# A change to a kernel

A Trainium2 kernel in raw Bass. Each change is traced through the code before it is run; then its result is given, and at the end why.

## The inputs

From the reference program:

~~~python
D_MODEL = 1024
BATCH = 1
SEQ = 256
DEPTH = 2
CHUNK = 64
PLE_DIM = 256
N_A_LAYERS = DEPTH // 2
N_B_LAYERS = DEPTH - N_A_LAYERS
N_DENSE = (DEPTH + 1) // 2
N_MOE = DEPTH // 2
RET_HEADS = 4
RET_QK_DIM = D_MODEL // RET_HEADS
RET_V_DIM = 2 * RET_QK_DIM
RET_QK_WIDTH = RET_HEADS * RET_QK_DIM
RET_V_WIDTH = RET_HEADS * RET_V_DIM
ROPE_BASE = 10000.0
ATT_HEADS = 16
ATT_HEAD_DIM = D_MODEL // ATT_HEADS
ATT_WIDTH = ATT_HEADS * ATT_HEAD_DIM
LEFT_CHUNKS = 8
BAND = (LEFT_CHUNKS + 1) * CHUNK
REL_CLIP = 256
N_REL = REL_CLIP + CHUNK
D_FF_DENSE = 2816
N_EXPERTS = 8
TOP_K = 2
D_FF_EXPERT = 3584
EPS = 1e-6
HEAD_DIM = 64
N_SB = 6
N_DSA = 6
N_IDX = 8
IDX_DIM = 64
TOPK_MAX = 256
N_HG = 4
HG_DK = 128
HG_DV = 64
D_FF = 4 * D_MODEL
ROPE_THETA = 500000.0
ROT_DIM = HEAD_DIM // 4
Q_BLOCK = 128
HG_CHUNK = 64
F_MIN = 1e-12
NEG = -1e30
W_SB = N_SB * HEAD_DIM
W_DSA = N_DSA * HEAD_DIM
W_HF = N_HG * HG_DK
W_HV = N_HG * HG_DV
IDX_SCALE = (IDX_DIM * N_IDX) ** -0.5
def setup_inputs(seed=0):
    out = dict(first_inputs(seed))
    for name, value in second_inputs(seed + 1).items():
        if name != "x":
            out[name + "_2"] = value
    return out
def setup_inputs(seed=0):
    import zlib
    import numpy as np
    out = dict(_drawn_inputs(seed))
    spreads = {}
    factors = {'norm_mix_2': 4.253,
     'qn_dsa_2': 8.0,
     'kn_dsa_2': 8.0,
     'hgrn_lb_2': 8.0,
     'hgrn_onorm_2': 8.0,
     'norm_mlp_2': 3.416}
    for name, (base, spread) in spreads.items():
        noise = np.random.default_rng([zlib.crc32(name.encode()), seed]).standard_normal(out[name].shape)
        drawn = base * np.exp(spread * noise) if base else spread * noise
        out[name] = __import__('jax').numpy.asarray(drawn.astype(out[name].dtype))
    for name, factor in factors.items():
        out[name] = (out[name] * factor).astype(out[name].dtype)
    return out
~~~

## The kernel

This version passes the check below. Parts that the changes do not touch are left out, as marked.

~~~python
from contextlib import ExitStack
import numpy as np
import concourse.bass as bass
from concourse import mybir
F32 = mybir.dt.float32
F32R = mybir.dt.float32r
I32 = mybir.dt.int32
U8 = mybir.dt.uint8
U32 = mybir.dt.uint32
ALU = mybir.AluOpType
ACT = mybir.ActivationFunctionType
AX = mybir.AxisListType
P = 128
S, D = 256, 1024
TT, KD = S // P, D // P
# ... lines 16 to 31 left out
CAP = 128
# ... lines 33 to 35 left out
RING = 5
HIGHS = 3
# ... lines 38 to 65 left out
    half = DK_R // 2
# ... lines 67 to 87 left out
class Ledger:
# ... lines 89 to 91 left out
    def up(self, sem, n=1):
        self.count[sem] = self.count.get(sem, 0) + n
        return n
    def at(self, sem, less=0):
        value = self.count.get(sem, 0) - less + (CREDIT if sem in self.m.credited else 0)
        if self.turn is not None and sem in self.per:
# ... lines 98 to 100 left out
    def next(self, sem, n=1):
# ... lines 102 to 107 left out
        for sem, n in per.items():
# ... lines 109 to 112 left out
    def leave(self, whole=True):
        for sem, n in self.per.items():
            assert not whole or self.count[sem] == self.began[sem] + n, (sem, self.count[sem], n)
        self.turn, self.per = None, {}
class TensorSide(Ledger):
    def __init__(self, pe, m):
        super().__init__(m)
        self.pe, self.read, self.unreturned, self.returned = pe, 0, 0, m.slabs_read
# ... lines 121 to 123 left out
    def room(self, ring, after=0):
        return self.given(ring.full, self.count.get(ring.full, 0) + after - 1)
    def bank(self, ring, after=0):
        return self.m.ps[:, ring.banks[(self.count.get(ring.full, 0) + after) % 2], :]
    def emptied(self, ring, less=0):
# ... lines 129 to 137 left out
    def split_products(self, out, a, b, start, stop):
        first = self.mm(out, a[0], b[0], start, False)
        self.mm(out, a[1], b[0], False, False)
        return first, self.mm(out, a[0], b[1], False, stop)
    def mm(self, out, lhsT, rhs, start=True, stop=True):
        return self.pe.matmul(out, lhsT, rhs, start=start, stop=stop, skip_group_check=True)
    def done_with(self, n=1):
        self.unreturned += n
    def give_back(self, ins):
        if self.unreturned:
            ins.then_inc(self.returned, self.up(self.returned, self.unreturned))
            self.unreturned = 0
class Slab:
# ... lines 151 to 153 left out
    def shaped(self, slot):
        return slot[:, 0:self.chunks * self.width].rearrange("p (k n) -> p k n", k=self.chunks)
    def loads(self, slot):
        return [(self.shaped(slot), self.source)]
class JoinedSlab(Slab):
    def __init__(self, name, w, row, chunks, groups):
        self.parts = [Slab(name, w, row, chunks, col, n) for col, n in groups]
        self.name, self.chunks, self.width = name, chunks, sum(n for _, n in groups)
    def loads(self, slot):
        out, at, view = [], 0, self.shaped(slot)
        for part in self.parts:
# ... lines 165 to 174 left out
def rows(name, w, first, n):
    return [Slab(name, w, (first + c) * P, min(2, n - c), 0, D) for c in range(0, n, 2)]
def mlp_slabs(name, up, down, steps):
    out = []
    for s in range(steps + 1):
        if s < steps:
            for k, w in enumerate(up):
# ... lines 182 to 185 left out
def weight_stream(w):
# ... lines 187 to 199 left out
    values = [wide("a.v", w["w_kv"], D + g * 512) for g in range(2)]
# ... lines 201 to 206 left out
    for l in range(LAYERS2):
# ... lines 208 to 219 left out
        out += rows("2.sb", w["w_br_sb_2"][l], 0, 3)
# ... lines 221 to 226 left out
def landings(stream):
    return [16 * sum(len(slab.parts) if isinstance(slab, JoinedSlab) else 1 for slab in stream[n % RING:n + 1:RING])
# ... lines 229 to 250 left out
def place(nc, ctx):
    m = Machine()
    sb = lambda name, shape, dt=F32: ctx.enter_context(nc.sbuf_tensor(name, shape, dt))
    m.twins = {}
    def split_sb(name, shape):
        view = sb(name, shape)[tuple(slice(None) for _ in shape)]
        size = 4 * int(np.prod(shape[1:]))
        m.twins[name] = nc.alloc_sbuf_tensor_at(name + "_rounded", shape, F32R, offset=nc.sbuf_base - size)
# ... lines 259 to 265 stand in the diff
    m.gain = sb("gain", [P, G_ROWS])
    m.router = sb("router", [P, KD, EXPERTS])
    m.norm_final = sb("norm_final_all", [P, D])
    m.qn = sb("qn", [P, LAYERS2, DH])
    m.kn = sb("kn", [P, LAYERS2, DH])
    m.onorm = sb("onorm", [P, LAYERS2, DH])
    m.small = sb("small", [P, 192])
    m.plan = sb("plan", [1, ITEMS + 2], I32)
    m.ring = split_sb("ring", [P, RING, SLAB])
    m.high = split_sb("high", [P, HIGHS, SLAB])
    m.arena = split_sb("arena", [P, ARENA])
# ... lines 277 to 284 left out
    m.bias_clear = sem("bias_clear")
    m.p_in0 = sem("p_in0")
    m.p_in1 = sem("p_in1")
    m.vector_step = sem("vector_step")
    m.scalar_step = sem("scalar_step")
# ... lines 290 to 295 stand in the diff
    m.a_drained = sem("a_drained")
    m.v_full = sem("v_full")
    m.v_drained = sem("v_drained")
    m.acc_full = sem("acc_full")
    m.acc_drained = sem("acc_drained")
# ... lines 301 to 358 left out
    m.mv = PsumRing(m.m_v_full, m.m_v_drained, (6, 7))
    m.my = PsumRing(m.m_y_full, m.m_y_drained, (2, 3))
    m.n = PsumRing(m.n_full, m.n_drained, (2, 3))
    m.nv = PsumRing(m.n_full, m.n_drained, (6, 7))
    m.junk = m.xn
    m.eps = m.small[:, 191:192]
    m.diag = m.xn[:, :, 0:P]
    m.late_sum, m.late_root = m.small[:, 70:72], m.small[:, 68:70]
    m.late_rstd, m.late_square = m.small[:, 64:66], m.small[:, 66:68]
    m.row_diag = m.xn[:, 1, 0:2 * P].rearrange("p (t n) -> p t n", t=TT)
    m.rows = m.xn[:, 1, 2 * P:4 * P]
# ... lines 370 to 391 left out
    m.e_gate = a.take(TT, D)
# ... lines 393 to 395 left out
    m.a_q, m.a_k, m.a_v = a.take(KD, S), a.take(KD, S), a.take(TT, D)
# ... lines 397 to 404 left out
    m.pick = a.take(TT, CAP)
    m.pickg = a.take(TT, CAP)
    m.pickT = a.take(TT, P)
    m.xg, m.xg_high, m.xg_low = a.take(KD, CAP), a.take(KD, CAP), a.take(KD, CAP)
    m.m_s = a.take(STEP_MOE)
    m.m_h_low, m.m_h_high = a.take(4, CAP), a.take(4, CAP)
    m.y_high = a.take(D)
    m.y_low = m.xg.rearrange("p c n -> p (c n)")
    m.seat = a.take(TT, ITEMS + 1)
# ... lines 414 to 481 left out
def scalar_norm(act, L, m, casts=1, turned=True, ahead=(0, 0)):
    act.activation(m.small[:, 185:186], m.eps, ACT.Sqrt)
    for t in range(TT):
# ... lines 485 to 488 left out
        act.activation(m.small[:, 32 + t:33 + t], m.small[:, t:t + 1], ACT.Sqrt, bias=m.eps, scale=1.0 / D).then_inc(
# ... lines 490 to 493 left out
    for t in range(TT if casts else 0):
        if ahead[t]:
            scalar_split(act, L, m, ahead[t])
        for half in range(2):
            act.wait_ge(m.n.drained, L.next(m.n.drained))
            for x, high in outs:
                at = (slice(None), slice(4 * half, 4 * half + 4), slice(t * P, (t + 1) * P))
                act.activation(as_rounded(m, high[at]), x[at], ACT.Copy).then_inc(m.cast, L.up(m.cast))
# ... lines 502 to 506 left out
def vector_norm(dve, L, m, outs, keep=False, lows=(None, None)):
# ... lines 508 to 512 left out
    for t in range(TT):
        for half in range(2):
# ... lines 515 to 520 left out
        if not keep:
            for half in range(2):
                dve.wait_ge(m.cast, L.count.get(m.cast, 0) + (2 * t + half) * len(outs) + 1)
                _, x, high = outs[0]
                dve.tensor_tensor(as_rounded(m, x[at(t, half)]), x[at(t, half)], as_rounded(m, high[at(t, half)]),
                                  ALU.subtract).then_inc(m.parted, L.up(m.parted))
# ... lines 527 to 530 left out
    for _, x, high in outs[1:]:
        dve.wait_ge(m.cast, L.at(m.cast))
        for t in range(TT):
            for half in range(2):
                dve.tensor_tensor(as_rounded(m, x[at(t, half)]), x[at(t, half)], as_rounded(m, high[at(t, half)]),
                                  ALU.subtract).then_inc(m.parted, L.up(m.parted))
def tensor_norm_tile(pe, L, m, t, keep=False):
    pe.wait_ge(m.xn_ready, L.next(m.xn_ready))
    for half in range(2):
        pe.wait_ge(m.n.drained, L.room(m.n))
        bank = L.bank(m.n)
# ... lines 542 to 555 left out
        bank = m.ps[:, 0, :]
    else:
        pe.wait_ge(ring.drained, L.room(ring))
        bank = L.bank(ring)
# ... lines 560 to 567 left out
    bank = L.bank(m.nv)
    for c in range(4):
        k = 4 * half + c
        ins = pe.transpose(bank[:, c * P:(c + 1) * P], m.h[:, t, k * P:(k + 1) * P], m.ident)
# ... lines 572 to 579 left out
    for half in range(2):
# ... lines 581 to 606 left out
        ins = dve.scalar_tensor_tensor(part, m.ps[:, 2 * t + half, :], m.late_square[:, t:t + 1], part, ALU.mult, ALU.add)
    else:
        ins = dve.tensor_tensor(part, part, m.ps[:, 2 * t + half, :], ALU.add)
# ... lines 610 to 612 left out
    bank = L.filled(m.nv).rearrange("p (c n) -> p c n", c=4)
    g = m.gain[:, gain + 4 * half:gain + 4 * half + 4].unsqueeze(2).broadcast_to([P, 4, P])
    dve.tensor_tensor(m.xT[part_of(half, t)], bank, g, ALU.mult).then_inc(m.n.drained, L.up(m.n.drained))
def vector_part_low(dve, L, m, half, t):
    dve.wait_ge(m.cast, L.next(m.cast))
    at = part_of(half, t)
    dve.tensor_tensor(as_rounded(m, m.xT[at]), m.xT[at], as_rounded(m, m.xT_high[at]), ALU.subtract).then_inc(
# ... lines 620 to 623 left out
def vector_halves_into(dve, L, m, gain, late=False):
# ... lines 625 to 643 left out
        ins = dve.tensor_scalar(m.row_diag[:, t, :], m.ident, m.late_rstd[:, t:t + 1], None, ALU.mult)
# ... lines 645 to 648 left out
    bank = L.bank(m.v)
    for t in range(TT):
        ins = L.mm(bank[:, t * P:(t + 1) * P], m.c("ones"), m.row_diag[:, t, :])
# ... lines 652 to 657 left out
    bank = L.filled(m.v)
    dve.tensor_copy(m.rows, bank[:, 0:S]).then_inc(m.v.drained, L.up(m.v.drained))
    dve.wait_ge(m.v.drained, L.at(m.v.drained))
def scalar_part_high(act, L, m, half, t):
    act.wait_ge(m.n.drained, L.next(m.n.drained))
    at = part_of(half, t)
    act.activation(as_rounded(m, m.xT_high[at]), m.xT[at], ACT.Copy).then_inc(m.cast, L.up(m.cast))
def scalar_late_root(act, L, m, t):
# ... lines 666 to 669 left out
    act.activation(m.late_root[:, t:t + 1], m.late_sum[:, t:t + 1], ACT.Sqrt, bias=m.eps, scale=1.0 / D).then_inc(
        m.norm_roots, L.up(m.norm_roots))
def scalar_halves_into(act, L, m):
    for half, t in BY_HALF:
# ... lines 674 to 678 left out
        for half in range(2):
# ... lines 680 to 683 left out
        for half in range(2):
            vector_part_scaled(dve, L, m, half, t, gain)
        for half in range(2):
# ... lines 687 to 692 left out
        for half in range(2):
            tensor_turned_part(pe, L, m, half, t)
def tensor_norm(pe, L, m, keep=False):
# ... lines 696 to 698 left out
def scalar_split(act, L, m, used=1):
    L.used += used
    while L.rounded < min(L.used + AHEAD, L.limit):
# ... lines 702 to 706 left out
        act.activation(as_rounded(m, m.highs[n % HIGHS][:, 0:size]), m.slots[n % RING][:, 0:size],
                       ACT.Copy).then_inc(m.rounded, 1)
        L.rounded += 1
def vector_lows(dve, L, m, used=1):
    L.used += used
    while L.rounded < min(L.used + AHEAD, L.limit):
        n, slab = L.rounded, m.stream[L.rounded]
        size = slab.chunks * slab.width
        slot = m.slots[n % RING][:, 0:size]
        dve.wait_ge(m.rounded, n + 1)
        dve.tensor_tensor(as_rounded(m, slot), slot,
                          as_rounded(m, m.highs[n % HIGHS][:, 0:size]), ALU.subtract).then_inc(
            m.slabs_split, 1)
        L.rounded += 1
def vector_split(dve, L, m, x, high):
    dve.tensor_copy(as_rounded(m, high), x).then_inc(m.vector_step, L.up(m.vector_step))
    dve.wait_ge(m.vector_step, L.at(m.vector_step))
    dve.tensor_tensor(as_rounded(m, x), x, as_rounded(m, high), ALU.subtract).then_inc(m.parted, L.up(m.parted))
def as_rounded(m, view):
    return bass.AP(tensor=m.twins[view.tensor.name], offset=view.offset, ap=view.ap)
def parts(m, x, high):
    return as_rounded(m, high), as_rounded(m, x)
# ... lines 729 to 732 left out
    bank = L.bank(ring)
# ... lines 734 to 744 left out
    bank = L.bank(ring)
    for k in range(KD):
        first, ins = L.split_products(bank[:, 0:S], [p[:, k, f * P:(f + 1) * P] for p in w],
                                      [p[:, k, :] for p in x], k == 0, k == KD - 1)
# ... lines 749 to 759 left out
        bank = L.bank(ring)
# ... lines 761 to 774 left out
    for half in range(2):
# ... lines 776 to 795 left out
        bank = L.bank(ring)
# ... lines 797 to 810 left out
    bank = L.bank(ring)
# ... lines 812 to 817 left out
        first, ins = L.split_products(bank[:, 0:n], [p[:, k, t * P:(t + 1) * P] for p in x],
                                      [p[:, k % 4, :] for p in w[k // 4]], k == 0, k == KD - 1)
# ... lines 820 to 830 left out
        first, ins = L.split_products(banks[t][:, 0:n], [p[:, k, t * P:(t + 1) * P] for p in x],
                                      [p[:, k % 4, :] for p in w[half]], k == 0, k == KD - 1)
# ... lines 833 to 841 left out
    for half in range(2):
# ... lines 843 to 853 left out
def tensor_rows(pe, L, m, name, x, chunks, first, last, by_tile=False):
# ... lines 855 to 875 left out
        for half in range(2):
# ... lines 877 to 886 left out
def tensor_out(pe, L, m, name, x, chunk, n, by_tile=False):
# ... lines 888 to 905 left out
    bank = L.filled(m.v)
    dve.tensor_copy(m.gain[:, 0:G_ROWS], bank[:, 0:G_ROWS]).then_inc(m.v.drained, L.up(m.v.drained))
    dve.wait_ge(m.v.drained, L.at(m.v.drained))
def vector_constants(dve, L, m):
# ... lines 910 to 920 left out
    for k, (out, quarter) in enumerate(((m.sin, 0.0), (m.cos, 0.25))):
# ... lines 922 to 925 left out
        dve.tensor_scalar(turns, t, magic, None, ALU.subtract).then_inc(m.vector_step, L.up(m.vector_step))
# ... lines 927 to 946 left out
    bank = L.bank(m.v)
    pe.transpose(bank[:, 0:G_ROWS], m.r_rows[0:G_ROWS, :], m.ident[0:G_ROWS, 0:G_ROWS]).then_inc(
        m.v.full, L.up(m.v.full))
def tensor_head_values(pe, L, m, h):
    v = lambda j: m.r_v[:, j, h * DV_R:(h + 1) * DV_R]
    for t in range(TT):
        pe.wait_ge(m.v.drained, L.room(m.v))
        bank = L.bank(m.v)
        if t == 0:
            L.mm(bank, m.r_s[:, h, 0:P], v(0)).then_inc(m.v.full, L.up(m.v.full))
        else:
            L.give_back(L.mm(bank, m.r_s[:, h, P:S], v(0), True, False))
            L.mm(bank, m.r_s[:, h, S:S + P], v(1), False, True).then_inc(m.v.full, L.up(m.v.full))
# ... lines 960 to 962 left out
        bank = L.bank(m.v)
# ... lines 964 to 991 left out
        bank = L.bank(m.v)
# ... lines 993 to 1015 left out
def scalar_retention(act, L, m):
    def gate(g, t):
        act.wait_ge(m.a.full, L.next(m.a.full))
        bank = L.filled(m.a)
# ... lines 1020 to 1028 left out
    for g in range(4):
        scalar_split(act, L, m, 2)
        for t in range(TT):
            act.wait_ge(m.a.full, L.next(m.a.full))
            bank = L.filled(m.a)
            act.activation(m.r_v[:, t, g * 512:(g + 1) * 512], bank, ACT.Copy).then_inc(m.a.drained, L.up(m.a.drained))
# ... lines 1035 to 1056 left out
        bank = L.filled(m.v)
# ... lines 1058 to 1065 left out
        bank = L.filled(m.v).rearrange("p (c n) -> p c n", c=4)
# ... lines 1067 to 1081 left out
        bank = L.filled(m.v).rearrange("p (c n) -> p c n", c=2)
# ... lines 1083 to 1096 left out
        bank = L.filled(m.v)
# ... lines 1098 to 1116 left out
    bank = L.bank(ring)
    for half in range(2):
# ... lines 1119 to 1128 left out
def tensor_mlp(pe, L, m, name, steps, gated, sums=None, turned=False):
# ... lines 1130 to 1156 left out
        bank = L.filled(m.a)
# ... lines 1158 to 1167 left out
def vector_mlp(dve, L, m, steps, gated, gain=None):
    for s in range(steps):
# ... lines 1170 to 1186 left out
        dve.tensor_copy(as_rounded(m, high), x).then_inc(m.hidden, L.up(m.hidden))
        dve.wait_ge(m.hidden, L.at(m.hidden))
        dve.tensor_tensor(as_rounded(m, x), x, as_rounded(m, high), ALU.subtract).then_inc(m.parted, L.up(m.parted))
# ... lines 1190 to 1200 left out
        for half, t in BY_HALF:
# ... lines 1202 to 1207 left out
    bank = L.bank(m.v)
# ... lines 1209 to 1251 left out
    bank = L.filled(m.v)
# ... lines 1253 to 1272 left out
def tensor_scores(pe, L, m, q, k, ring):
    pe.wait_ge(ring.drained, L.room(ring))
    bank = L.bank(ring)
    L.give_back(L.mm(bank[:, TILE_KEYS[0]], q[:, 0:P], k[:, 0:P]))
    L.mm(bank[:, TILE_KEYS[1]], q[:, P:S], k[:, 0:S]).then_inc(ring.full, L.up(ring.full))
def tensor_stick_scores(pe, L, m, h):
# ... lines 1279 to 1281 left out
    bank = L.bank(m.a)
# ... lines 1283 to 1285 left out
    L.mm(bank[:, 2 * P:3 * P], m.ident, m.c("neg_strict"), False, True).then_inc(m.a.full, L.up(m.a.full))
def tensor_turn_probs(pe, L, m, p):
    pe.wait_ge(m.a.drained, L.room(m.a))
    bank = L.bank(m.a)
    for b in range(3):
        ins = pe.transpose(bank[:, b * P:(b + 1) * P], p[:, b * P:(b + 1) * P], m.ident)
# ... lines 1292 to 1295 left out
def tensor_values(pe, L, m, h, v, pT):
    pe.wait_ge(m.a.drained, L.room(m.a))
    bank = L.bank(m.a)
    rows = slice(DH * (h % 2), DH * (h % 2) + DH)
    L.mm(bank[rows, 0:S], v(0), pT[:, 0:S], True, False)
    L.mm(bank[rows, P:S], v(1), pT[:, S:S + P], False, True).then_inc(m.a.full, L.up(m.a.full))
# ... lines 1302 to 1305 left out
        ins = act.activation(p[:, at], s[:, at], ACT.Exp,
                             bias=m.small[:, 84 + 2 * (h % 2) + t:85 + 2 * (h % 2) + t],
                             accum_out=m.small[:, 88 + 2 * (h % 2) + t:89 + 2 * (h % 2) + t])
# ... lines 1309 to 1316 left out
def scalar_turned_probs(act, L, m, pT):
    act.wait_ge(m.a.full, L.next(m.a.full))
    bank = L.filled(m.a)
    act.activation(pT, bank[:, 0:384], ACT.Copy).then_inc(m.a.drained, L.up(m.a.drained))
def scalar_head_out(act, L, m, h, out):
    act.wait_ge(m.a.full, L.next(m.a.full))
    bank = L.filled(m.a)
    rows = slice(DH * (h % 2), DH * (h % 2) + DH)
    act.activation(out[rows, :], bank[rows, 0:S], ACT.Copy).then_inc(m.a.drained, L.up(m.a.drained))
def vector_head_logits(dve, L, m, h, s, bias, scale):
    dve.wait_ge(m.v.full, L.next(m.v.full))
    bank = L.filled(m.v)
# ... lines 1329 to 1331 left out
        ins = dve.tensor_tensor_reduce(out=s[:, TILE_KEYS[t]], in0=bank[:, TILE_KEYS[t]],
                                       in1=bias(h, t), scale=scale, scalar=-3e38, op0=ALU.add,
                                       op1=ALU.max, accum_out=top[:, t:t + 1])
# ... lines 1335 to 1345 left out
        ins = dve.tensor_scalar(at, at, part[:, t:t + 1], None, ALU.mult)
# ... lines 1347 to 1411 left out
def scalar_band(act, L, m):
    def evict(out, scale=1.0):
        act.wait_ge(m.a.full, L.next(m.a.full))
        bank = L.filled(m.a)
        act.activation(out, bank[:, 0:out.shape[-1]], ACT.Copy, scale=scale).then_inc(m.a.drained, L.up(m.a.drained))
# ... lines 1417 to 1508 left out
class ExpertRun:
# ... lines 1510 to 1515 left out
        g, kind, half = slab
        return g // STEPS_MOE * ITEM_SLABS + ITEM_ORDER.index((g % STEPS_MOE, kind, half))
    def slot(self, pos):
# ... lines 1519 to 1531 left out
def expert_source(w, e, slab):
    g, kind, half = slab
    s = g % STEPS_MOE
    if kind == "down":
        row, chunks, col, width = s * STEP_MOE + half * 256, 2, 0, D
# ... lines 1537 to 1539 left out
def slot_order(m):
# ... lines 1541 to 1544 left out
    return places + [(None, slot) for slot in m.arena_slots]
def sync_experts(sp, m):
    fixed = ExpertRun(m, 0, FIXED)
    for pos, slab in enumerate(fixed.flat):
# ... lines 1549 to 1555 left out
        sp.dma_start(shaped_slab(slab[1], fixed.slot(pos)), expert_source(m.w, slice(e, e + 1), slab)).then_inc(
# ... lines 1557 to 1559 left out
    with sp.Fori(FIXED, n) as item:
        e = sp.value_load(m.plan[0:1, bass.ds(item, 1)], min_val=0, max_val=EXPERTS - 1)
        run = ExpertRun(m, item, 1)
        for pos, slab in enumerate(run.flat):
            sp.wait_ge(m.m_read, item * ITEM_SLABS + (pos - MRING + 1))
            sp.dma_start(shaped_slab(slab[1], run.slot(pos)), expert_source(m.w, bass.ds(e, 1), slab)).then_inc(
                m.m_landed[pos % MRING], 16)
    last = sp.value_load(m.plan[0:1, ITEMS + 1:ITEMS + 2], min_val=EXPERTS - 1, max_val=ITEMS - 1)
    for k in range(RING):
        n_slab = m.before_experts + k
        slab, slot = m.stream[n_slab], n_slab % RING
        index = [place is m.slots[slot] for _, place in fixed.places].index(True)
        sp.wait_ge(m.m_read, last * ITEM_SLABS + (ITEM_SLABS + index - MRING + 1))
        for to, source in slab.loads(m.slots[slot]):
            sp.dma_start(to, source).then_inc(m.landed[slot], 16)
    held = [place is m.arena_slots[2] for _, place in fixed.places].index(True)
    sp.wait_ge(m.m_read, last * ITEM_SLABS + (ITEM_SLABS + held - MRING + 1))
    sync_embedding(sp, m, 1)
def items_of(eng, m):
    eng.wait_ge(m.plan_ready, 1)
# ... lines 1580 to 1593 stand in the diff
                L.give_back(ins)
def tensor_scatter(pe, L, m, t):
    for b in (2 * t, 2 * t + 1):
        pe.wait_ge(m.my.drained, L.room(m.my))
        bank = L.bank(m.my)
        chosen, at = as_rounded(m, m.pickT[:, b // 2, :]), slice((b % 2) * 512, (b % 2 + 1) * 512)
        L.give_back(L.mm(bank, chosen, as_rounded(m, m.y_high[:, at]), True, False))
        L.mm(bank, chosen, as_rounded(m, m.y_low[:, at]), False, True).then_inc(m.my.full, L.up(m.my.full))
def tensor_experts(pe, L, m):
# ... lines 1603 to 1605 left out
    bank = L.bank(m.v)
    for t in range(TT):
        for k in range(KD):
            ins = L.mm(bank[:, 8 * t:8 * t + 8], m.xT[:, k, t * P:(t + 1) * P], m.router[:, k, :], k == 0, k == KD - 1)
            if t and k == KD - 1:
                ins.then_inc(m.v.full, L.up(m.v.full))
            else:
                L.give_back(ins)
# ... lines 1614 to 1616 left out
    bank = L.bank(m.v)
    L.mm(bank[:, 0:8], m.c("upto"), m.chosen[:, 0, :])
    L.mm(bank[:, 8:16], m.c("ones"), m.chosen[:, 0, :], True, False)
    L.mm(bank[:, 8:16], m.c("upto"), m.chosen[:, 1, :], False, True)
    L.mm(bank[:, 16:24], m.c("ones"), m.chosen[:, 0, :], True, False)
    L.mm(bank[:, 16:24], m.c("ones"), m.chosen[:, 1, :], False, True).then_inc(m.v.full, L.up(m.v.full))
# ... lines 1623 to 1625 left out
    L.returned = m.m_read
    tensor_items(pe, L, m, ExpertRun(m, 0, FIXED))
    items = items_of(pe, m)
    per = {m.ma.full: 8, m.mv.full: 8, m.my.full: 12}
# ... lines 1630 to 1639 left out
    for half in range(2):
        tensor_scatter(pe, L, m, half)
    L.leave(False)
    L.returned = m.slabs_read
    pe.wait_ge(m.ma.drained, items * 8 + CREDIT)
    pe.wait_ge(m.mv.drained, items * 8 + CREDIT)
    pe.wait_ge(m.my.drained, items * 12 + CREDIT)
def tensor_expert_products(pe, L, m, run, slab, outs, x, start, stop):
    _, kind, half = slab
    pos = run.position(slab)
    low = shaped_slab(kind, run.slot(pos))
    pe.wait_ge(m.m_split, run.first * ITEM_SLABS + (pos + 1))
    w = parts(m, low, shaped_slab(kind, run.high(pos)))
    chunks = low.shape[1]
    for c in range(chunks):
        for n, out in enumerate(outs):
# ... lines 1656 to 1659 left out
            L.give_back(first)
# ... lines 1661 to 1664 left out
def tensor_expert_up(pe, L, m, run, g, kind, ring):
    x = (as_rounded(m, m.xg_high), as_rounded(m, m.xg_low))
    pe.wait_ge(ring.drained, L.room(ring))
    bank = L.bank(ring)
    for half in range(2):
        ins = tensor_expert_products(pe, L, m, run, (g, kind, half), [bank], x, half == 0, half == 1)
    ins.then_inc(ring.full, L.up(ring.full))
def tensor_expert_turn(pe, L, m):
    pe.wait_ge(m.mv.drained, L.emptied(m.mv))
    pe.wait_ge(m.my.drained, L.room(m.my))
    bank = L.bank(m.my)
    for c in range(4):
        ins = pe.transpose(bank[:, c * P:(c + 1) * P], m.m_s[:, c * P:(c + 1) * P], m.ident)
        if c == 3:
            ins.then_inc(m.my.full, L.up(m.my.full))
        else:
            L.give_back(ins)
    return L.emptied(m.my)
def tensor_expert_down(pe, L, m, run, g, turned):
    hidden = (as_rounded(m, m.m_h_high), as_rounded(m, m.m_h_low))
    item, s = (g - 1) // STEPS_MOE, (g - 1) % STEPS_MOE
    pe.wait_ge(m.my.drained, turned)
    if s == 0 and not (run.opening and item == 0):
        pe.wait_ge(m.m_acc_drained, 2 * (run.first + item))
    for half in range(2):
        tensor_expert_products(pe, L, m, run, (g - 1, "down", half), [m.ps[:, 0, :], m.ps[:, 1, :]], hidden,
                               s == 0 and half == 0, s == STEPS_MOE - 1 and half == 1)
def tensor_items(pe, L, m, run):
    for g in range(run.n * STEPS_MOE):
        item, s = g // STEPS_MOE, g % STEPS_MOE
        follows = g > 0 or not run.opening
        if s == 0:
# ... lines 1697 to 1704 stand in the diff
                tensor_warm(pe, L, m, m.ma, 6)
            pe.wait_ge(m.m_xg, run.first + (item + 1))
        tensor_expert_up(pe, L, m, run, g, "gate", m.ma)
        if s:
            turned = tensor_expert_turn(pe, L, m)
        if s == 3:
            pe.wait_ge(m.ma.drained, L.room(m.ma))
            bank = L.bank(m.ma)
            for t in range(TT):
                L.give_back(pe.transpose(bank[:, t * P:(t + 1) * P], m.pick[:, t, :], m.ident))
            for t in range(TT):
                ins = L.mm(bank[:, TT * P:TT * P + 8], m.pickg[:, t, :], m.c("ones")[:, 0:8], t == 0, t == 1)
            ins.then_inc(m.ma.full, L.up(m.ma.full))
        tensor_expert_up(pe, L, m, run, g, "up", m.mv)
# ... lines 1719 to 1723 left out
def scalar_expert_highs(act, m, run, g, kinds, halves=(0, 1)):
    for kind in kinds:
        for half in halves:
# ... lines 1727 to 1731 left out
            act.activation(as_rounded(m, run.high(pos)), run.slot(pos), ACT.Copy).then_inc(m.m_rounded, 1)
def scalar_expert_turned(act, L, m):
    act.wait_ge(m.my.full, L.next(m.my.full))
    bank = L.filled(m.my)
    act.activation(as_rounded(m, m.m_h_high).rearrange("p c n -> p (c n)"), bank, ACT.Copy).then_inc(m.m_turned, 1)
def scalar_expert_sums(act, m, item):
    act.wait_ge(m.m_sums, 2 * item)
    for n in range(2):
        act.activation(as_rounded(m, m.y_high[:, n * 512:(n + 1) * 512]), m.ps[:, n, :], ACT.Copy,
                       scale=m.slot_share[:, 0:1]).then_inc(m.m_y_high, 1)
def scalar_items(act, L, m, run):
    for g in range(run.n * STEPS_MOE):
        item, s = g // STEPS_MOE, g % STEPS_MOE
        follows = item or not run.opening
        if s == 0 and follows:
# ... lines 1747 to 1753 left out
        if s == 0:
            L.up(m.my.full)
        act.wait_ge(m.ma.full, L.next(m.ma.full))
        bank = L.filled(m.ma)
        act.activation(m.m_s, bank, ACT.Silu).then_inc(m.ma.drained, L.up(m.ma.drained))
        if s == 3:
            act.wait_ge(m.ma.full, L.next(m.ma.full))
            bank = L.filled(m.ma)
            act.activation(as_rounded(m, m.pickT).rearrange("p t n -> p (t n)"), bank[:, 0:TT * P], ACT.Copy)
            act.activation(m.slot_share, bank[:, TT * P:TT * P + 8], ACT.Copy).then_inc(
                m.ma.drained, L.up(m.ma.drained))
        if s in (1, 2) and follows:
            L.up(m.my.full, 2)
        if s + 1 < STEPS_MOE:
            scalar_expert_highs(act, m, run, g + 1, ("gate", "up"))
        scalar_expert_highs(act, m, run, g, ("down",))
def scalar_experts(act, L, m):
    fixed = ExpertRun(m, 0, FIXED)
    act.wait_ge(m.slabs_read, m.before_experts)
# ... lines 1773 to 1778 stand in the diff
    per = {m.ma.full: 8, m.ma.drained: 8, m.my.full: 12}
    with act.Fori(FIXED, items) as turn:
        L.enter(turn, per, FIXED)
        scalar_items(act, L, m, ExpertRun(m, turn, 1))
# ... lines 1783 to 1786 left out
    L.limit = len(m.stream)
    slot = m.before_experts % HIGHS
    act.wait_ge(m.m_read, last * ITEM_SLABS + (ITEM_SLABS - HIGH_ORDER[::-1].index(slot)))
# ... lines 1790 to 1793 left out
def vector_route(dve, L, m):
    dve.wait_ge(m.v.full, L.next(m.v.full))
    bank = L.filled(m.v)
# ... lines 1797 to 1804 left out
    dve.tensor_tensor(m.small[:, 108:110], m.top[:, :, 1], m.top[:, :, 0], ALU.subtract).then_inc(
# ... lines 1806 to 1809 left out
    for t in range(TT):
        dve.tensor_scalar(m.hot1[:, t, :], m.c("expert"), first[:, t, 0:1], None, ALU.is_equal)
        dve.tensor_scalar(m.hot2[:, t, :], m.c("expert"), first[:, t, 1:2], None, ALU.is_equal).then_inc(
# ... lines 1813 to 1832 left out
    bank = L.filled(m.v)
# ... lines 1834 to 1841 left out
    dve.tensor_scalar(m.seat[:, :, 0:EXPERTS], m.posm, -1.0, None, ALU.add).then_inc(m.vector_step, L.up(m.vector_step))
# ... lines 1843 to 1845 left out
def vector_plan(dve, L, m):
# ... lines 1847 to 1853 left out
    dve.tensor_tensor(m.hit, by_k(m.rank), by_r(m.c("rank")), ALU.is_equal).then_inc(m.vector_step, L.up(m.vector_step))
# ... lines 1855 to 1862 left out
    dve.tensor_tensor(m.same, m.extra_e.unsqueeze(2).broadcast_to([P, EXTRA, EXPERTS]),
                      m.c("expert").unsqueeze(1).broadcast_to([P, EXTRA, EXPERTS]), ALU.is_equal).then_inc(
                          m.vector_step, L.up(m.vector_step))
    dve.wait_ge(m.vector_step, L.at(m.vector_step))
    for t in range(TT):
        for out, what in ((m.seat, m.posm), (m.share, m.gates)):
# ... lines 1869 to 1874 left out
        extra = m.seat[:, t, EXPERTS:ITEMS]
        dve.tensor_tensor(extra, extra, m.extra_c, ALU.subtract).then_inc(m.vector_step, L.up(m.vector_step))
# ... lines 1877 to 1879 left out
    dve.memset(m.seat[:, :, ITEMS:ITEMS + 1], -1.0)
# ... lines 1881 to 1888 left out
        m.vector_step, L.up(m.vector_step))
    dve.wait_ge(m.vector_step, L.at(m.vector_step))
    dve.tensor_copy(m.plan[0:1, :], m.planf[0:1, :]).then_inc(m.plan_ready, L.up(m.plan_ready))
def vector_picks(dve, m, item):
# ... lines 1893 to 1899 stand in the diff
        dve.wait_ge(ring.full, L.next(ring.full))
        bank = L.filled(ring).rearrange("p (c n) -> p c n", c=4)
        gain = m.gain[:, G_FFN + 8 + 4 * half:G_FFN + 12 + 4 * half].unsqueeze(2).broadcast_to([P, 4, CAP])
        dve.tensor_tensor(m.xg[:, 4 * half:4 * half + 4, :], bank, gain, ALU.mult).then_inc(
            ring.drained, L.up(ring.drained))
    dve.wait_ge(m.mv.drained, L.at(m.mv.drained))
    dve.wait_ge(m.my.drained, L.at(m.my.drained))
    dve.tensor_copy(as_rounded(m, m.xg_high), m.xg).then_inc(m.m_xg_rounded, 1)
    dve.wait_ge(m.m_xg_rounded, item + 1)
    dve.tensor_tensor(as_rounded(m, m.xg_low), m.xg, as_rounded(m, m.xg_high), ALU.subtract).then_inc(m.m_xg, 1)
def vector_scattered(dve, L, m, t):
    for half in range(2):
        dve.wait_ge(m.my.full, L.next(m.my.full))
        bank = L.filled(m.my)
        part = m.h[:, t, half * 512:(half + 1) * 512]
        dve.tensor_tensor(part, part, bank, ALU.add).then_inc(m.my.drained, L.up(m.my.drained))
def vector_expert_lows(dve, m, run, g, kinds, halves=(0, 1)):
    for kind in kinds:
        for half in halves:
            pos = run.position((g, kind, half))
            slot = run.slot(pos)
            dve.wait_ge(m.m_rounded, run.first * ITEM_SLABS + (pos + 1))
            dve.tensor_tensor(as_rounded(m, slot), slot, as_rounded(m, run.high(pos)), ALU.subtract).then_inc(
                m.m_split, 1)
def vector_expert_turned(dve, L, m, turned):
    dve.wait_ge(m.my.full, L.next(m.my.full))
    bank = L.filled(m.my)
    dve.wait_ge(m.m_turned, turned)
    dve.tensor_tensor(as_rounded(m, m.m_h_low).rearrange("p c n -> p (c n)"), bank,
                      as_rounded(m, m.m_h_high).rearrange("p c n -> p (c n)"), ALU.subtract).then_inc(
        m.my.drained, L.up(m.my.drained))
def vector_shared(dve, m, item):
    for n in range(2):
        dve.wait_ge(m.m_y_high, 2 * item - 1 + n)
        at = slice(n * 512, (n + 1) * 512)
        dve.scalar_tensor_tensor(as_rounded(m, m.y_low[:, at]), m.ps[:, n, :], m.slot_share[:, 0:1],
                                 as_rounded(m, m.y_high[:, at]), ALU.mult, ALU.subtract).then_inc(m.m_acc_drained, 1)
def vector_items(dve, L, m, run):
    for g in range(run.n * STEPS_MOE):
        item, s = g // STEPS_MOE, g % STEPS_MOE
        follows = item or not run.opening
        if s == 0 and follows:
# ... lines 1942 to 1956 left out
        dve.wait_ge(m.mv.full, L.next(m.mv.full))
        bank = L.filled(m.mv)
        dve.tensor_tensor(m.m_s, m.m_s, bank, ALU.mult).then_inc(m.mv.drained, L.up(m.mv.drained))
        if s == 3:
            L.up(m.ma.drained)
        if s in (1, 2) and follows:
# ... lines 1963 to 1971 left out
def vector_experts(dve, L, m):
# ... lines 1973 to 1975 left out
    vector_route(dve, L, m)
    dve.sem_inc(m.mv.drained, CREDIT)
    dve.sem_inc(m.my.drained, CREDIT)
    vector_picks(dve, m, 0)
# ... lines 1980 to 1985 stand in the diff
    with dve.Fori(FIXED, items) as turn:
        L.enter(turn, per, FIXED)
        vector_items(dve, L, m, ExpertRun(m, turn, 1))
    L.leave()
# ... lines 1990 to 1993 left out
    L.limit = len(m.stream)
    vector_lows(dve, L, m, -1)
    vector_shared(dve, m, last + 1)
    for t in range(TT):
        vector_scattered(dve, L, m, t)
        dve.wait_ge(m.my.drained, L.at(m.my.drained))
# ... lines 2000 to 2010 left out
def tensor_turn(pe, L, m, blocks, ring=None):
    ring = ring or m.v
    pe.wait_ge(ring.drained, L.room(ring))
    bank = L.bank(ring)
    for n, block in enumerate(blocks):
        ins = pe.transpose(bank[:, n * P:(n + 1) * P], block, m.ident)
        if n == len(blocks) - 1:
            ins.then_inc(ring.full, L.up(ring.full))
        else:
            L.give_back(ins)
def tensor_level(pe, L, m, level):
# ... lines 2022 to 2026 left out
    for t in range(TT if level else 1):
        rows, cols = (slice(t * P, (t + 1) * P),) * 2 if level else (slice(0, P), slice(P, S))
        pe.wait_ge(m.v.drained, L.room(m.v))
        bank = L.bank(m.v)
        for h in range(HEADS_H):
            ins = L.mm(bank[:, h * P:(h + 1) * P], left[:, h, rows], right[:, h, cols])
            if h == HEADS_H - 1:
                ins.then_inc(m.v.full, L.up(m.v.full))
            else:
                L.give_back(ins)
# ... lines 2037 to 2043 left out
def tensor_mixer(pe, L, m, sums):
    x = parts(m, m.xT, m.xT_high)
# ... lines 2046 to 2078 left out
    bank = L.bank(m.v)
    for t in range(TT):
        for h in range(HEADS_H):
# ... lines 2082 to 2084 left out
            if t == 0:
                L.mm(out, m.pairs2[:, 0, at], v(0))
            else:
                L.mm(out, m.pairs2[:, 2, at], v(0), True, False)
                ins = L.mm(out, m.pairs2[:, 1, at], v(1), False, True)
                if h == HEADS_H - 1:
                    ins.then_inc(m.v.full, L.up(m.v.full))
                else:
                    L.give_back(ins)
# ... lines 2094 to 2131 left out
        for half in range(2):
# ... lines 2133 to 2144 left out
    bank = L.filled(m.a)
    act.activation(m.b_gate[:, t, block * 512:(block + 1) * 512], bank, func, scale=m.late_rstd[:, t:t + 1]).then_inc(
        m.a.drained, L.up(m.a.drained))
def scalar_tokens(act, L, m, out, root=False):
# ... lines 2149 to 2151 left out
    for t in range(TT):
        act.wait_ge(m.a.full, L.next(m.a.full))
        bank = L.filled(m.a)
        act.activation(out[:, t, :], bank[:, 0:out.shape[2]], ACT.Copy, scale=m.late_rstd[:, t:t + 1]).then_inc(
# ... lines 2156 to 2163 left out
    bank = L.filled(m.a)
# ... lines 2165 to 2169 left out
    bank = m.ps[:, m.a.banks[(full - 1) % 2], :]
# ... lines 2171 to 2179 left out
    bank = m.ps[:, m.a.banks[(full - 1) % 2], :].rearrange("p (c n) -> p c n", c=2)
# ... lines 2181 to 2205 left out
def scalar_sticks(act, L, m):
    for h in range(HEADS_S):
        act.wait_ge(m.a.full, L.next(m.a.full))
        bank = L.filled(m.a)
        act.activation(m.zs[h][:, TILE_KEYS[0]], bank[:, TILE_KEYS[0]], ACT.Copy, scale=m.late_rstd[:, 0:1])
        act.activation(m.zs[h][:, TILE_KEYS[1]], bank[:, TILE_KEYS[1]], ACT.Copy, scale=m.late_rstd[:, 1:2]).then_inc(
# ... lines 2212 to 2241 left out
def scalar_mixer(act, L, m, layer):
# ... lines 2243 to 2248 left out
    for t in range(TT):
        act.wait_ge(m.a.full, L.next(m.a.full))
        bank = L.filled(m.a)
        rstd = m.late_rstd[:, t:t + 1]
        act.activation(m.b_idx[:, t, 512:584], bank[:, 0:72], ACT.Copy, scale=rstd)
        act.activation(m.b_sv[:, t, :], bank[:, 72:456], ACT.Copy, scale=rstd).then_inc(
# ... lines 2255 to 2274 left out
        bank = L.filled(m.a)
# ... lines 2276 to 2296 left out
    for t in range(TT):
        for half in range(2):
# ... lines 2299 to 2301 left out
            act.activation(as_rounded(m, m.xT_high[at]), bank, ACT.Copy).then_inc(m.cast, L.up(m.cast))
# ... lines 2303 to 2309 left out
def vector_rope(dve, L, m, x, groups):
# ... lines 2311 to 2318 left out
    dve.tensor_tensor(x1, part[0], part[1], ALU.subtract).then_inc(m.vector_step, L.up(m.vector_step))
# ... lines 2320 to 2365 left out
def vector_lower_bounds(dve, L, m, layer):
# ... lines 2367 to 2370 left out
    dve.tensor_tensor(e, logit, top.unsqueeze(1).broadcast_to([P, 2, 4]), ALU.subtract).then_inc(
# ... lines 2372 to 2381 left out
    if layer == 0:
        dve.tensor_tensor(lb, e[:, 0, :], e[:, 0, :], ALU.subtract).then_inc(m.vector_step, L.up(m.vector_step))
        dve.wait_ge(m.vector_step, L.at(m.vector_step))
    else:
        dve.tensor_tensor(lb, e[:, 0, :], e[:, 1, :], ALU.add).then_inc(m.vector_step, L.up(m.vector_step))
        dve.wait_ge(m.vector_step, L.at(m.vector_step))
        dve.tensor_tensor(lb, lb, e[:, 0, :], ALU.subtract).then_inc(m.vector_step, L.up(m.vector_step))
# ... lines 2389 to 2392 left out
def vector_exponents(dve, L, m, level):
    half = HALVES[level]
    if level < 2:
# ... lines 2396 to 2398 left out
        if level == 0:
            dve.tensor_tensor(e[:, :, 0, :], total(0), b[:, :, 0, :], ALU.subtract).then_inc(
# ... lines 2401 to 2418 left out
        ins = dve.tensor_tensor(e[:, :, half:2 * half], b[:, :, half:2 * half], middle, ALU.subtract)
# ... lines 2420 to 2423 left out
        bank = L.filled(m.v)
# ... lines 2425 to 2428 left out
        bank = L.filled(m.v).rearrange("p (h n) -> p h n", h=HEADS_H)
# ... lines 2430 to 2464 left out
        half = HALVES[level]
# ... lines 2466 to 2477 left out
    bank = L.filled(m.v)
# ... lines 2479 to 2545 left out
def vector_stick(dve, L, m):
    for h in range(HEADS_S):
# ... lines 2548 to 2557 left out
        dve.tensor_tensor(s, z, m.cum, ALU.subtract).then_inc(m.logits, L.up(m.logits))
# ... lines 2559 to 2583 left out
def vector_mixer(dve, L, m, layer):
# ... lines 2585 to 2640 left out
    for t in range(TT):
        for half in range(2):
# ... lines 2643 to 2646 left out
            dve.tensor_tensor(as_rounded(m, m.xT[at]), bank, as_rounded(m, m.xT_high[at]), ALU.subtract).then_inc(
# ... lines 2648 to 2769 left out
def sync_tables(sp, m):
    w = m.w
    sp.dma_start(m.r_decay, w["decay"]).then_inc(m.decay_in, 16)
    for dst, src in ((m.norm_final[:, :], w["norm_final"].rearrange("(a d) -> a d", a=1).broadcast_to([P, D])),
# ... lines 2774 to 2796 left out
        "w_q_b", "rel_bias", "w_out_b", "w_gate_dense", "w_up_dense", "w_down_dense", "w_router", "w_gate_moe",
        "w_up_moe", "w_down_moe", "w_ple_up", "w_ple_gate", "norm_final", "norm_mix_2", "w_in_2", "qn_dsa_2",
        "kn_dsa_2", "hgrn_lb_2", "hgrn_onorm_2", "w_br_sb_2", "w_br_dsa_2", "w_br_hgrn_2", "w_out_2", "norm_mlp_2",
        "w_up_2", "w_down_2"]
# ... lines 2801 to 2807 stand in the diff
    for name, a in data.items():
        arrays[f"in_{name}"] = a
        w[name] = nc.dram_tensor(f"in_{name}", a.shape, mybir.dt.from_np(a.dtype), kind="ExternalInput").ap()
    out = nc.dram_tensor("out_dram", (1, S, D), F32, kind="ExternalOutput").ap()
    build(nc, w, out)
    return run(nc, [arrays], core_ids=[0]).results[0]["out_dram"]
~~~

## The check

Each version is built for the chip and then run in the instruction-level simulator with its race detector on. The run must end, and the outputs must be finite and agree with the reference within bounds. A version can fail by a data race, a semaphore race, a deadlock, NaN or inf, wrong values, a read of memory that it has not written, or a refusal by the build. The simulator fills memory that was never written with NaN and refuses most reads of bytes that still belong to an earlier tile.

## Change 1, to the kernel above

~~~diff
--- before.py
+++ after.py
@@ -259,7 +259,8 @@
         return view
     sem = lambda name: ctx.enter_context(nc.semaphore(name))
     m.h = sb("h", [P, TT, D])
-    m.xn = sb("xn", [P, TT, D])
+    m.xn = split_sb("xn", [P, TT, D])
+    m.xn_high = split_sb("xn_high", [P, TT, D])
     m.xT = split_sb("xT", [P, KD, S])
     m.xT_high = split_sb("xT_high", [P, KD, S])
     m.const = sb("const", [P, N_CONST])
@@ -290,6 +291,8 @@
     m.rounded = sem("rounded")
     m.slabs_split = sem("slabs_split")
     m.parted = sem("parted")
+    m.xn_rounded = sem("xn_rounded")
+    m.xn_split = sem("xn_split")
     m.slabs_read = sem("slabs_read")
     m.out_done = sem("out_done")
     m.a_full = sem("a_full")
@@ -1580,14 +1583,21 @@
     return eng.value_load(m.plan[0:1, ITEMS:ITEMS + 1], min_val=EXPERTS, max_val=ITEMS)
 def last_of(eng, m):
     return eng.value_load(m.plan[0:1, ITEMS + 1:ITEMS + 2], min_val=EXPERTS - 1, max_val=ITEMS - 1)
-def tensor_gather(pe, L, m, half, ring):
+def tensor_gather(pe, L, m, half, ring, whole):
+    if not whole:
+        pe.wait_ge(m.xn_split, TT)
     pe.wait_ge(ring.drained, L.room(ring))
     bank = L.bank(ring)
+    pick = m.pick if whole else as_rounded(m, m.pick)
+    terms = (m.xn,) if whole else parts(m, m.xn, m.xn_high)
     for c in range(4):
         k = 4 * half + c
         for t in range(TT):
-            ins = L.mm(bank[:, c * CAP:(c + 1) * CAP], m.xn[:, t, k * P:(k + 1) * P], m.pick[:, t, :],
-                       t == 0, t == 1)
+            for n, x in enumerate(terms):
+                ins = L.mm(bank[:, c * CAP:(c + 1) * CAP], x[:, t, k * P:(k + 1) * P], pick[:, t, :],
+                           t == 0 and n == 0, t == 1 and n == len(terms) - 1)
+                if n < len(terms) - 1:
+                    L.give_back(ins)
             if c == 3 and t:
                 ins.then_inc(ring.full, L.up(ring.full))
             else:
@@ -1697,8 +1707,8 @@
             if follows:
                 turned = tensor_expert_turn(pe, L, m)
             pe.wait_ge(m.m_picks, run.first + (item + 1))
-            tensor_gather(pe, L, m, 0, m.mv)
-            tensor_gather(pe, L, m, 1, m.my)
+            tensor_gather(pe, L, m, 0, m.mv, not follows)
+            tensor_gather(pe, L, m, 1, m.my, not follows)
             if follows:
                 tensor_expert_down(pe, L, m, run, g, turned)
             else:
@@ -1773,6 +1783,8 @@
     scalar_expert_highs(act, m, fixed, 0, ("gate", "up"))
     act.wait_ge(m.logits, L.next(m.logits))
     act.activation(m.small[:, 110:112], m.small[:, 108:110], ACT.Exp).then_inc(m.exps, L.up(m.exps))
+    for t in range(TT):
+        act.activation(as_rounded(m, m.xn_high[:, t, :]), m.xn[:, t, :], ACT.Copy).then_inc(m.xn_rounded, 1)
     act.sem_inc(m.ma.drained, CREDIT)
     scalar_items(act, L, m, fixed)
     items = items_of(act, m)
@@ -1893,7 +1905,7 @@
     for t in range(TT):
         seat, share = m.seat[:, t, bass.ds(item, 1)], m.share[:, t, bass.ds(item, 1)]
         dve.tensor_scalar(m.pickg[:, t, :], m.c("slot"), seat, share, ALU.is_equal, ALU.mult)
-        ins = dve.tensor_scalar(m.pick[:, t, :], m.c("slot"), seat, None, ALU.is_equal)
+        ins = dve.tensor_scalar(as_rounded(m, m.pick[:, t, :]), m.c("slot"), seat, None, ALU.is_equal)
     ins.then_inc(m.m_picks, 1)
 def vector_gathered(dve, L, m, item):
     for half, ring in ((0, m.mv), (1, m.my)):
@@ -1980,6 +1992,10 @@
     vector_gathered(dve, L, m, 0)
     vector_expert_lows(dve, m, fixed, 0, ("up",), (1,))
     vector_plan(dve, L, m)
+    dve.wait_ge(m.xn_rounded, TT)
+    for t in range(TT):
+        dve.tensor_tensor(as_rounded(m, m.xn[:, t, :]), m.xn[:, t, :], as_rounded(m, m.xn_high[:, t, :]),
+                          ALU.subtract).then_inc(m.xn_split, 1)
     vector_items(dve, L, m, fixed)
     items = items_of(dve, m)
     per = {m.mv.full: 8, m.mv.drained: 8, m.ma.drained: 8, m.my.full: 12, m.my.drained: 12}
@@ -2801,7 +2817,7 @@
 def kernel(**inputs):
     import concourse.bacc as bacc
     from concourse.bass_utils import run_bass_kernel_spmd as run
-    nc = bacc.Bacc("TRN2", target_bir_lowering=False, num_devices=1)
+    nc = bacc.Bacc("TRN2", target_bir_lowering=False, num_devices=1, dynamic_dma_scratch_size=1024)
     data = {name: np.ascontiguousarray(inputs[name]) for name in _INS}
     data.update(shape_constants())
     arrays, w = {}, {}
~~~

### Trace

1. Hunks in order.
   - `place`: `m.xn` becomes `split_sb("xn", [P, TT, D])`. A new `m.xn_high` of the same shape is added, 2 x 1024 x 4 = 8192 bytes per partition.
   - Two semaphores are added, `xn_rounded` and `xn_split`.
   - `tensor_gather` gains `whole`, a wait on `m.xn_split`, a second matmul term and a rounded view of `m.pick`.
   - `tensor_items` passes `not follows` as `whole`, with rings `m.mv` and `m.my`.
   - `scalar_experts` gains two Copy activations from `m.xn` to `m.xn_high`, which increment `xn_rounded`.
   - `vector_picks` writes `m.pick` through its rounded twin.
   - `vector_experts` gains a wait on `xn_rounded` and two in-place subtractions on `m.xn`, which increment `xn_split`.
   - `kernel` sets `dynamic_dma_scratch_size=1024`.

2. Names and views. `split_sb` allocates the F32 tensor, then a twin at `offset=nc.sbuf_base - size`, so both names cover the same bytes. `as_rounded` looks up `m.twins[view.tensor.name]`; "xn" and "xn_high" are now keys. `m.pick` comes from `a.take(TT, CAP)`, as `m.pickT` does, and `as_rounded(m, m.pickT)` already resolves through the arena's twin. `m.diag`, `m.rows` and `m.row_diag` slice and rearrange `m.xn`, now a view; the printed uses index or rearrange it, and `m.xT` is a view used the same way. Closed.

3. Space. The growth is 8192 bytes per partition. The Trainium skill's SBUF page gives 16 KiB per partition as the DMA-descriptor scratch, used for the SWDGE ring. A setting of 1024 would release 15360 bytes, more than the 8192 added. Does a DMA need that scratch? Every printed DMA is `sp.dma_start`, and the skill says HWDGE has no SBUF descriptor ring. Lines that might issue from GpSimd are left out, and so is the default of the argument, so a small doubt stays here.

4. Does ACT read `m.xn` only after it is written? The copies follow `act.wait_ge(m.logits, L.next(m.logits))`. DVE raises `logits` in `vector_route`, after waiting on `m.v.full` from the router matmuls. Those matmuls read `m.xT`, which derives from PE transposes gated by `pe.wait_ge(m.xn_ready, ...)`. The chain therefore runs from the `xn` writer through PE and DVE to ACT, whichever engine wrote `xn`. Closed by that chain.

5. Can DVE overwrite `xn` while ACT still reads it? Each copy carries `.then_inc(m.xn_rounded, 1)`, one per t, so the count is 1 after t=0 and 2 after t=1. DVE waits `m.xn_rounded >= TT`, which is 2 and needs both. The same wait covers the read of `m.xn_high`. The subtraction has identical output and first-input patterns, the form already used on ring slots. All three operands span partitions from 0, so the different-quadrant hazard of the VectorE page does not arise.

6. Can DVE overwrite `xn` while PE reads it in the item 0 gather? For g=0 of the opening run, `follows` is False and `whole` is True, so PE streams the F32 `m.xn`. The half 0 gather ends with `ins.then_inc(ring.full, ...)` at c=3, t=1 on `m.mv`; half 1 ends likewise on `m.my`. DVE runs `vector_gathered(dve, L, m, 0)` first, whose loop waits `ring.full` for both rings. The TensorE page states that matmuls start and complete in program order, so both final increments cover every gather read. After that come `vector_plan`, the wait and the subtraction. Router and transpose reads are earlier still. `tensor_warm(pe, L, m, m.ma, 6)` follows the gathers; what it reads is left out, and nothing printed says that it touches `xn`.

7. Do later gathers see the split? Item 1 has g > 0, hence `whole` False and `pe.wait_ge(m.xn_split, TT)`. The two subtractions raise `xn_split` to 1 and 2; the wait for 2 needs both, and through DVE's wait it also covers ACT's two writes of `xn_high`. Inside the dynamic loop the same constant wait passes at once, because no printed line clears the semaphore. The count is not entered in any `per` dictionary and needs none. N_MOE = 1, so the absolute values are used once.

8. Deadlock? ACT order is gate/up highs, `logits`, Exp with `exps`, two copies, credit on `ma.drained`, `scalar_items`. The copies wait on nothing new. DVE's new wait needs only those copies, which sit directly behind the Exp. PE item 0 has no `xn_split` wait; its first wait for `ma.drained` room may be delayed by the copies but is not dependent on DVE's new wait. PE item 1 waits on `xn_split`, which DVE raises before entering `vector_items`, without needing PE beyond the item 0 gather. There is no cycle.

9. Matmul trips and increments in a split gather. For c=0: t=0,n=0 start=True; t=0,n=1 False; t=1,n=0 False; t=1,n=1 stop=True. So four terms accumulate where there were two. For c=3 the last matmul alone increments `ring.full`. The inner `if n < len(terms) - 1` gives back on n=0 only; the outer branch acts on n=1, so no instruction receives two increments. `give_back` clears `unreturned`, so nothing is counted twice. A start flag clears the whole bank's bits, but the preceding c groups are complete then and hold their data; the middle trip c=2 does not revisit c=0 or c=1. Columns stay within 4 x 128 = 512 fp32, one bank.

10. Dtypes. In a split gather, `x` is F32R from `parts`, and `pick` is F32R. In the whole gather both are F32, so types never mix within a matmul. Every byte of `pick` is written through the twin by `tensor_scalar(... ALU.is_equal)` before `m_picks`. DVE F32R outputs exist already in `vector_shared`. Reading `m.pick` as F32 in the whole gather and in the s == 3 transposes sees the same 4-byte values, 0.0 or 1.0, which rounding leaves exact. `pickg` is unchanged.

11. Values. `xn_high` is the rounded `xn`, and the low part is the rounded difference. Each column of `pick` has at most one 1 over all tokens, because seats are distinct slots of an expert, so a gathered value is high + low, the error class the other split products already accept. The order of the `parts` result, (high, low), does not affect the sum. `xn` is destroyed only after the last unsplit gather. Do later uses of `m.xn`, such as `m.junk` and `m.row_diag`, need its old contents? `junk` and `row_diag` are rewritten before use in the second half; no printed line reads the full-precision `xn` after the experts.

12. Reuse of `pick` between items: `vector_picks` keeps its place and increments `m_picks` as before. PE reads still end at the gather and at the s == 3 transposes; the change adds reads only inside the gather, before its `ring.full`. `m.xn_high` is a fresh allocation, read only by DVE and PE after the waits above.

13. Weighing. The riskiest new access is DVE's in-place overwrite of `xn`; the two `ring.full` waits in `vector_gathered` and `dve.wait_ge(m.xn_rounded, TT)` close it against PE and ACT. The remaining doubt is the reduced DMA scratch and the unseen body of `tensor_warm`, neither of which shows a fault in the printed code. The forecast is that the version passes.

Verdict before the run: it passes the check (chance of passing: 84 in 100).

### Result

The version read memory that it had not written, or went out of bounds.

~~~text
RuntimeError: Attempt to read data for sbuf tensor arena (id: 28) accessed memory that's potentially conflicting with
  - arena_rounded_55 (line 258, 
~~~

## Trying a fix

The message, cut after `(line 258,`, refuses a read through `arena` of bytes that conflict with `arena_rounded_55`, the twin made in `split_sb`. `m.pick` is taken from the arena. The changed line in `vector_picks` writes it through `as_rounded`, but the item 0 gather reads it as F32 `m.pick`, and the s == 3 `pe.transpose` does so for every item. Step 10 compared only values and missed that the bytes then belong to the twin. A repair can give each reader bytes written under its own name. Rounding every read does not fit: the whole gather pairs `pick` with F32 `m.xn`, and the transpose pairs it with F32 `m.ident`. So `m.pick` returns to F32, and a second small tensor, written only as rounded, serves the split gathers.

~~~diff
--- before.py
+++ after.py
@@ -262,4 +262,5 @@
     m.xn = split_sb("xn", [P, TT, D])
     m.xn_high = split_sb("xn_high", [P, TT, D])
+    m.pick_split = split_sb("pick_split", [P, TT, CAP])
     m.xT = split_sb("xT", [P, KD, S])
     m.xT_high = split_sb("xT_high", [P, KD, S])
@@ -1589,5 +1590,5 @@
     pe.wait_ge(ring.drained, L.room(ring))
     bank = L.bank(ring)
-    pick = m.pick if whole else as_rounded(m, m.pick)
+    pick = m.pick if whole else as_rounded(m, m.pick_split)
     terms = (m.xn,) if whole else parts(m, m.xn, m.xn_high)
     for c in range(4):
@@ -1906,5 +1907,6 @@
         seat, share = m.seat[:, t, bass.ds(item, 1)], m.share[:, t, bass.ds(item, 1)]
         dve.tensor_scalar(m.pickg[:, t, :], m.c("slot"), seat, share, ALU.is_equal, ALU.mult)
-        ins = dve.tensor_scalar(as_rounded(m, m.pick[:, t, :]), m.c("slot"), seat, None, ALU.is_equal)
+        dve.tensor_scalar(m.pick[:, t, :], m.c("slot"), seat, None, ALU.is_equal)
+        ins = dve.tensor_scalar(as_rounded(m, m.pick_split[:, t, :]), m.c("slot"), seat, None, ALU.is_equal)
     ins.then_inc(m.m_picks, 1)
 def vector_gathered(dve, L, m, item):
~~~

Every printed read of `m.pick` now finds F32 writes, and `pick_split` is only written and read rounded. Its last write raises `m_picks`, behind the other DVE writes. The gather reads it before the s == 3 reads of `m.pick`, so the existing reuse order likely covers it. The cost is 1024 bytes per partition, within the 7168 likely left of the released scratch. A hidden read of old `m.xn`, for example in `tensor_warm`, is the main remaining risk; a pass is likely. Chance of passing: 84 in 100.

The patched version passed the check.

The run confirms that giving each reader bytes written under its own name passes the check; the patched version was not run on a chip. By the code the patch only quiets the check, since the gathers and the transposes see the same values as in change 1. It adds no wait, and costs 1024 bytes per partition and one more write per tile for each item. The cause's "F32 `m.ident`" is inferred, since its allocation is left out. The second tensor could instead hold the plain copy, read by the whole gather and the transposes.

## Why change 1 failed

The rule, inferred from the refusal and the passing run, is that for most reads bytes must be read under the name that last wrote them. `m_picks` gave order, which is not enough. Before the change, `vector_picks` wrote `m.pick` plainly and its printed readers read it plainly.

By the code, only the checker objects: both names share an address and element size, and 0.0 and 1.0 survive rounding exactly.

The trace in hindsight. Step 10 went wrong. It recorded that "Every byte of `pick` is written through the twin" and then took "the same 4-byte values" as enough; whether the simulator accepts a read under the other name was not asked. Step 2 had already noted that both names cover one range, and closed there. Step 12 revisited `pick` without looking at names.

The passing kernel showed the discipline. `pickT` is written by `as_rounded(m, m.pickT)` and read in `tensor_scatter` by `as_rounded(m, m.pickT[:, b // 2, :])`. `m.y_low` shares bytes with `m.xg`, but `vector_gathered` rewrites `m.xg` under its plain name before reading it plainly. Setting the one writer of `m.pick` beside its two plain readers would have shown the fault.

Step 13 ranked the `xn` overwrite as the riskiest access; the patched version keeps that overwrite and passes. Its list of remaining doubts, the DMA scratch and `tensor_warm`, left out the plain reads of `pick`, so its forecast of a pass was wrong.

To carry over. When a change moves a write onto an aliasing twin such as `as_rounded(m, view)`, list every reader of those bytes and check whether each uses the name last written, since this simulator refuses most reads through the other name. Under this simulator, equal bytes and a correct semaphore do not make a read through the other name legal.
